# A change to a kernel

A Trainium2 kernel in raw Bass. Each change is traced through the code before it is run; then its result is given, and at the end why.

## The inputs

From the reference program:

~~~python
D_MODEL = 1024
BATCH = 1
SEQ = 256
DEPTH = 2
MEM_LEN = 256
EPS = 1e-6
MIX_WIDTH = D_MODEL
GROUP_WIDTH = MIX_WIDTH // 4
GLA_HEADS = 4
GLA_DV = GROUP_WIDTH // GLA_HEADS
GLA_DK = GLA_DV // 2
GLA_RANK = 16
GLA_TAU = 16.0
GLA_CHUNK = 64
POOL_WINDOWS = (2, 4, 8, 16)
POOL_GROUPS = len(POOL_WINDOWS)
POOL_CG = GROUP_WIDTH // POOL_GROUPS
DSA_HEADS = 4
DSA_DH = GROUP_WIDTH // DSA_HEADS
IDX_HEADS = 8
IDX_DIM = 32
DSA_TOPK_MAX = 256
DSA_QBLOCK = 128
SGU_GROUPS = 4
SGU_CHUNK = 128
SGU_CG = GROUP_WIDTH // SGU_GROUPS
REL_BUCKETS = 32
REL_MAX_DIST = 128
XA_HEADS = 4
XA_DH = 64
D_FF = 2816
N_EXPERTS = 8
TOP_K = 2
D_FF_EXPERT = 3584
IN_SPLITS = (
    GLA_HEADS * GLA_DK, GLA_HEADS * GLA_DK, GROUP_WIDTH, GROUP_WIDTH, GLA_RANK,
    GROUP_WIDTH,
    GROUP_WIDTH, GROUP_WIDTH, GROUP_WIDTH, IDX_HEADS * IDX_DIM, IDX_DIM, IDX_HEADS,
    2 * GROUP_WIDTH,
)
IN_WIDTH = sum(IN_SPLITS)
kernel_name = 'hybrid_parallel_group_block'
F32 = jnp.float32
~~~

The reference program's inputs, by name, type and shape:

~~~text
x: float32 [1, 256, 1024]
mem: float32 [1, 256, 1024]
rel_bias: float32 [32, 4]
final_norm: float32 [1024]
norm_mix: float32 [2, 1024]
w_in: float32 [2, 1024, 2616]
gla_wa2: float32 [2, 16, 128]
gla_ba: float32 [2, 128]
gla_norm: float32 [2, 256]
pool_w: float32 [2, 4, 64, 64]
pool_b: float32 [2, 4, 64]
pool_scale: float32 [2, 256]
sgu_ln_g: float32 [2, 256]
sgu_ln_b: float32 [2, 256]
sgu_w: float32 [2, 4, 128, 128]
sgu_b: float32 [2, 4, 128]
w_out: float32 [2, 1024, 1024]
norm_xa: float32 [2, 1024]
norm_mem: float32 [2, 1024]
xa_wq: float32 [2, 1024, 256]
xa_wkv: float32 [2, 1024, 512]
xa_wo: float32 [2, 256, 1024]
norm_ffn: float32 [2, 1024]
ffn_w1: float32 [1, 1024, 2816]
ffn_w3: float32 [1, 1024, 2816]
ffn_w2: float32 [1, 2816, 1024]
router: float32 [1, 1024, 8]
moe_w1: float32 [1, 8, 1024, 3584]
moe_w3: float32 [1, 8, 1024, 3584]
moe_w2: float32 [1, 8, 3584, 1024]
~~~

## The kernel

This version passes the check below. Parts that the changes do not touch are left out, as marked.

~~~python
import math
from contextlib import ExitStack
import numpy as np
import concourse.bass as bass
from concourse import mybir
P = 128
F32 = mybir.dt.float32
F32R = mybir.dt.float32r
I32 = mybir.dt.int32
U8 = mybir.dt.uint8
ALU = mybir.AluOpType
ACT = mybir.ActivationFunctionType
AX = mybir.AxisListType.X
SEQ, D, DEPTH, MEM = 256, 1024, 2, 256
TT = SEQ // P
KT = D // P
GW = 256
EPS = 1e-6
HEADS = 4
GLA_DK, GLA_DV, GLA_RANK, CHUNK = 32, 64, 16, 64
IDX_HEADS, IDX_DIM, TOPK = 8, 32, 64
DH = 64
WINDOWS = (2, 4, 8, 16)
PAD = 16
N_EXP, FE, FF = 8, 3584, 2816
BUCKETS, MAX_DIST = 32, 128
IN_W = 2616
RING = 7
LAYER_TURNS = 5
JOB_TURNS = 3
FC = 512
NCH = FE // FC
MAX_JOBS = N_EXP + 3
PIECE, NB = 1024, 4
QP = 4096 // PIECE
JOB_UNITS = [(1, 0), (3, 0)] + [x for c in range(1, NCH) for x in ((1, c), (3, c), (2, c - 1))] + [(2, NCH - 1)]
UNIT_OF = {x: u for u, x in enumerate(JOB_UNITS)}
JOB_PIECES = QP * len(JOB_UNITS)
FFN_TILES = (4, 3, 3, 3, 3, 3, 3)
FFN_PIECES = [x for f in range(FF // P) for x in ((1, f), (3, f), (2, f - 1)) if x[1] >= 0] + [(2, FF // P - 1)]
FFN_EARLY = 2
FFN_WHERE = [(c, k, n) for c, n in enumerate(FFN_TILES) for k in range(n)]
def after(unit):
    return QP * UNIT_OF[unit] + QP - 1 + NB
NEG, MARK, HALF = -3.0e38, -3.4e38, -3.2e38
C_AQ, C_AV, C_AG, C_LR, C_BU = 0, 256, 512, 768, 784
C_CQ, C_CK, C_CV, C_QI, C_KI, C_WI, C_UV = 1040, 1296, 1552, 1808, 2064, 2096, 2104
IN_UNITS = ((C_QI, C_UV), (0, 512), (C_AG, C_BU), (C_CQ, C_CV), (C_CV, C_QI), (C_BU, C_CQ), (C_UV, IN_W))
U_QI, U_A, U_AG, U_CQ, U_CV, U_BU, U_UV = range(7)
U_WKV, U_WOUT, U_WQ, U_WO = 0, 1, 5, 6
WOUT_ORDER = (1, 0, 3, 2)
R_MIX, R_XA, R_MEM, R_FFN, R_BA, R_PB, R_PS, R_SB, N_ROWS = 0, 8, 16, 24, 32, 33, 35, 37, 41
CONST = {}
# ... lines 54 to 58 left out
CONST_W = _at
def shape_constants():
# ... lines 61 to 63 left out
    def put(name, v):
        c[:, CONST[name][0]:CONST[name][1]] = v
# ... lines 66 to 80 left out
    gla = np.ascontiguousarray(np.tile(gla[:, None, :], (1, HEADS, 1)).reshape(P, HEADS * P)).astype(np.float32)
# ... lines 82 to 90 left out
def build(nc, A, out):
    ctx = ExitStack()
    with ctx:
        def sb(name, shape, dt=F32):
            return ctx.enter_context(nc.sbuf_tensor(name, shape, dt))
        def sem(name):
            return ctx.enter_context(nc.semaphore(name))
# ... lines 98 to 122 left out
        def over(name, shape):
            n = 4 * int(np.prod(shape[1:]))
            assert over.at + n <= over.end
            t = nc.alloc_sbuf_tensor_at(name, shape, F32R, offset=base + over.at, align_bytes=32)
            over.at += n
            return t
# ... lines 129 to 160 left out
        y_hi = nc.alloc_sbuf_tensor_at("y_hi", [P, 2, FC], F32R, offset=uvg_at, align_bytes=32)
        y_lo0 = nc.alloc_sbuf_tensor_at("y_lo0", [P, FC], F32R, offset=score_at, align_bytes=32)
        y_lo = [y_lo0, y_lo1]
        fa_lo = nc.alloc_sbuf_tensor_at("fa_lo", [P, 2, SEQ], F32R, offset=score_at, align_bytes=32)
        def cc(name, a=0, b=None):
            lo, hi = CONST[name]
            return cst[:, lo + a:hi if b is None else lo + b]
        ident = cc("ident")
        ps = [ctx.enter_context(nc.psum_tensor(f"bank{i}", [P, 512], F32)) for i in range(8)]
        def v3(t, a, b, x):
            return t[:, a:b].rearrange("p (x y) -> p x y", x=x)
        def xT(kt, bank0=0):
            return ps[bank0 + kt // 2][:, 256 * (kt % 2):256 * (kt % 2) + 256]
        def norm_no(layer, u):
            return (4, 1) if u == 0 else (3, 2 + u)
        def count(layer, no, each, off):
            if isinstance(no, int):
                return each * (no - 1) + off
            return layer * (each * no[0]) + (each * (no[1] - 1) + off)
# ... lines 180 to 213 left out
        j_gate = st[:, 76:78]
# ... lines 215 to 222 left out
        S = {n: sem(n) for n in names}
        arrived = [sem(f"arrived{i}") for i in range(RING)]
        slot_free = [sem(f"slot_free{i}") for i in range(RING)]
        GROUPS = ("qi", "ki", "a", "av", "lr", "ag", "logit", "q", "k", "cv", "bu", "uv0", "uv1", "kx", "vx", "y", "xq", "wout", "xout")
        ENDS = {"ki": (U_QI, 0), "av": (U_A, 0), "ag": (U_AG, 0), "k": (U_CQ, 0), "cv": (U_CV, 0), "bu": (U_BU, 0),
# ... lines 228 to 231 left out
        rev = nc.dram_tensor("bias_scratch", (HEADS, 384), F32, kind="Internal")
        block = ctx.enter_context(nc.Block())
        def chain(eng, s):
            n = [0]
            def link(ins):
                n[0] += 1
                ins.then_inc(s, 1)
                eng.wait_ge(s, n[0])
            def restart():
                n[0] = 0
                eng.sem_clear(s)
            return link, restart
        def rows(ap, n):
            return ap.rearrange("(r c) -> r c", c=P)
        def ffn_piece(i):
            w, f = FFN_PIECES[i]
            c, k, n = FFN_WHERE[f]
            u = 3 * c + (0, 2, 1)[w - 1]
            slot = ring[:, u % RING, :]
            weights = slot[:, k * D:k * D + D] if w == 2 else v3(slot, 0, KT * n * P, KT)[:, :, P * k:P * k + P]
            return u, k == 0, k == n - 1, weights
        def ffn_buf(bufs, i):
            return bufs[:, (i + NB - FFN_EARLY) % NB, :]
        def as_piece(w, buf):
            return buf if w == 2 else v3(buf, 0, PIECE, KT)
# ... lines 257 to 275 left out
                def unit(t, s, dst, src):
                    sp.wait_ge(slot_free[s], 1)
                    sp.wait_ge(slot_free[s], turn[t])
                    sp.dma_start(dst, src).then_inc(arrived[s], 16)
# ... lines 280 to 320 left out
            def job_loads(j, e):
                turns = [sp.snap(j * JOB_TURNS + (2 * LAYER_TURNS - 3 + t + 1)) for t in range(JOB_TURNS)]
                ex = bass.ds(e, 1)
                for u, (w, c) in enumerate(JOB_UNITS):
                    slot = ring[:, u % RING, :]
                    sp.wait_ge(slot_free[u % RING], 1)
                    sp.wait_ge(slot_free[u % RING], turns[u // RING])
                    if w == 2:
                        dst, src = v3(slot, 0, 4096, 4), A["moe_w2"][0, ex, FC * c:FC * c + FC, :]
                    else:
                        dst, src = v3(slot, 0, 4096, KT), A[f"moe_w{w}"][0, ex, :, FC * c:FC * c + FC]
                    sp.dma_start(dst, src.rearrange("e (k p) c -> p (e k) c", p=P)).then_inc(arrived[u % RING], 16)
# ... lines 333 to 349 left out
        def _(gp):
            link, restart = chain(gp, S["g_chain"])
            def take_wait():
                link(gp.tensor_tensor(tick[:, 0:1], tick[:, 1:2], tick[:, 1:2], ALU.add))
            link(gp.memset(tick[:, :], 0.0))
            link(gp.memset(eps[:, :], EPS))
            gp.memset(zeros[:, :], 0.0).then_inc(S["zeroed"], 1)
            gp.memset(pwbd[:, :, :], 0.0).then_inc(S["par_free"], 1)
            gp.wait_ge(S["zeroed"], 1)
            gp.wait_ge(S["bias_row"], 1)
            gp.dma_start(rev[:, :], gla[0:HEADS, 512:896]).then_inc(S["bias_rows"], 16)
            gp.wait_ge(S["bias_rows"], 16)
            for i2 in range(2):
                gp.dma_start(hank[i2][:, :, :], bass.AP(rev, 2 * i2 * 384, [[1, P], [384, 2], [1, 256]]))\
                  .then_inc(S["bias_hank"], 16)
            gp.wait_ge(S["loaded_mem"], 48)
            link(gp.tensor_copy(gmask[:, :], uvg[:, 1, :]))
            with gp.Fori(0, DEPTH) as layer:
                L1 = gp.snap(layer + 1)
                first, second = gp.snap(layer * 2 + 1), gp.snap(layer * 2 + 2)
                landed1 = gp.snap(layer * (16 * LAYER_TURNS) + 32)
                restart()
                gp.wait_ge(S["scored"], second)
                take_wait()
                gp.memset(r2[:, :], 0.0).then_inc(S["r2_zero"], 1)
                for t in (bu, pw1, pw2):
                    link(gp.memset(t[:, :, 0:PAD], 0.0))
                gp.wait_ge(S["pcol_done"], L1)
                gp.wait_ge(arrived[U_WKV], landed1)
                take_wait()
                for k in range(KT):
                    w = ring[:, U_WKV, 512 * k:512 * k + 512]
                    i = gp.tensor_scalar(w, w, pcol[:, R_MEM + k:R_MEM + k + 1], None, ALU.mult)
                i.then_inc(S["wkv_scaled"], 1)
                gp.wait_ge(g_ev["bu"], L1)
                t1 = slice(PAD, PAD + SEQ)
                def shifted(k):
                    return slice(PAD - k, PAD + SEQ - k)
                inv = v3(cc("inv"), 0, 512, 2)
                def mean_less_self(src, p0, m):
                    link(gp.tensor_tensor(src[p0:p0 + 64, m, t1], src[p0:p0 + 64, m, t1], inv[p0:p0 + 64, m, :],
                                          ALU.mult))
                    return gp.tensor_tensor(bu[p0:p0 + 64, m, t1], src[p0:p0 + 64, m, t1], bu[p0:p0 + 64, m, t1],
                                            ALU.subtract)
                link(gp.tensor_tensor(pw1[:, :, t1], bu[:, :, t1], bu[:, :, shifted(1)], ALU.add))
                link(gp.tensor_tensor(pw2[:, :, t1], pw1[:, :, t1], pw1[:, :, shifted(2)], ALU.add))
                link(mean_less_self(pw1, 0, 0))
                link(mean_less_self(pw2, 64, 0))
                link(gp.tensor_tensor(pw1[:, 1, t1], pw2[:, 1, t1], pw2[:, 1, shifted(4)], ALU.add))
                link(gp.tensor_tensor(pw2[:, 1, t1], pw1[:, 1, t1], pw1[:, 1, shifted(8)], ALU.add))
                link(mean_less_self(pw1, 0, 1))
                mean_less_self(pw2, 64, 1).then_inc(S["pool_out"], 1)
                gp.wait_ge(S["pool_out"], L1)
        @block.scalar
        def _(act):
            link, restart = chain(act, S["a_chain"])
            def root_mean(src, junk, t):
                link(act.activation(junk, src[:, t, :], ACT.Square, accum_out=ss[:, t:t + 1]))
                act.activation(rms[:, t:t + 1], ss[:, t:t + 1], ACT.Sqrt, bias=eps[:, :], scale=1.0 / D)\
                   .then_inc(S["rms_ready"], 1)
            def normed_out(layer, no, dst, g0, bank0=0):
                for b in (1, 3):
                    act.wait_ge(S["xT_ps"], count(layer, no, 4, 4 if g0 is None else b + 1))
                    for kt in (2 * b, 2 * b + 1):
                        i = act.activation(dst[:, kt, :], xT(kt, bank0), ACT.Copy,
                                           scale=1.0 if g0 is None else pcol[:, g0 + kt:g0 + kt + 1])
                i.then_inc(S["xT_a"], 1)
            act.wait_ge(S["zeroed"], 1)
            with act.Fori(0, DEPTH) as layer:
# ... lines 419 to 421 left out
                def group(name):
                    act.wait_ge(g_ps[name], ended[ENDS[name][1]] if name in ENDS else L1)
                def norm(u, g0, between=None):
                    for t in range(TT):
                        act.wait_ge(S["h_upd"], layer * 6 + (2 * u + t + 1))
                        root_mean(h, r2[:, 0:1024], t)
                    if between is not None:
                        between()
                    normed_out(layer, norm_no(layer, u), xnT, g0)
                restart()
                def out_of(name, dst, src, func=ACT.Copy):
                    group(name)
                    act.activation(dst, src, func).then_inc(g_ev[name], 1)
                def parameters():
                    act.wait_ge(S["pcol_ps"], L1)
                    act.activation(pcol[:, :], ps[3][:, 0:N_ROWS], ACT.Copy).then_inc(S["pcol_done"], 1)
                    act.wait_ge(S["pcol_done"], L1)
                norm(0, R_MIX, parameters)
                with act.If(layer < 1):
                    act.wait_ge(S["bias_ps"], 1)
                    act.activation(gla[0:HEADS, 512:896], ps[7][0:HEADS, 0:384], ACT.Copy).then_inc(S["bias_row"], 1)
                group("ki")
                for q in range(4):
# ... lines 445 to 458 left out
                act.wait_ge(S["ws_ps"], L1)
                act.activation(wsT[:, :, :], v3(ps[4], 0, 512, 4), ACT.Copy).then_inc(S["ws_done"], 1)
                out_of("a", gla[:, 0:512], ps[6][:, :])
                out_of("av", av[:, :, :], v3(ps[7], 0, 512, 2))
# ... lines 463 to 482 left out
                for q in range(4):
                    i = act.activation(qbd[32 * q:32 * q + 32, :, q, :],
                                       aqT[32 * q:32 * q + 32, :].rearrange("p (t i) -> p t i", t=2), ACT.Copy)
                i.then_inc(S["qbd_done"], 1)
                out_of("k", kT[:, :, :], v3(ps[4], 0, 512, 2))
                act.wait_ge(S["kd_ps"], L1)
                act.activation(kdr, v3(ps[2], 0, 256, 2), ACT.Copy).then_inc(S["kdr_done"], 1)
                out_of("bu", bu[:, :, PAD:PAD + SEQ], v3(ps[6], 0, 512, 2))
                out_of("uv0", uvg[:, 0, :], ps[7][:, :], ACT.Gelu_apprx_tanh)
# ... lines 492 to 508 left out
                act.wait_ge(S["pt1_ps"], L1)
                act.activation(pT_mix[1][:, 4:8, :], v3(ps[1], 0, 512, 4), ACT.Copy).then_inc(S["pt1_a"], 1)
                act.wait_ge(S["mt_ps"], L1)
                act.activation(mixT[:, 6:8, :], v3(ps[6], 0, 512, 2), ACT.Copy).then_inc(S["mt_a"], 1)
                norm(1, R_XA)
                out_of("xq", qT[:, :, :], v3(ps[4], 0, 512, 2))
# ... lines 515 to 522 left out
                for t in range(TT):
                    act.wait_ge(S["xpt_ps"], second if t else first)
                    act.activation(pT_x[t][:, 4:8, :], v3(ps[5 + 2 * t], 0, 512, 4), ACT.Copy)\
                       .then_inc(S["xpt_a"], 1)
                def split(i):
                    w = FFN_PIECES[i][0]
                    u, begins, _, weights = ffn_piece(i)
                    if begins:
                        act.wait_ge(arrived[u % RING], 16 * (3 + u // RING))
                    act.wait_ge(S["piece_free"], i + 1)
                    act.activation(as_piece(w, ffn_buf(w_hi, i)), weights, ACT.Copy).then_inc(S["hi_ready"], 1)
                def early():
                    with act.If(layer < 1):
                        act.wait_ge(g_ps["xout"], ENDS["xout"][1] + 2)
                        for i in range(FFN_EARLY):
                            split(i)
                norm(2, R_FFN, early)
                with act.If(layer < 1):
                    act.wait_ge(S["xT_v"], 4)
                    act.wait_ge(S["xT_a"], 4)
                    for k2 in range(2):
                        act.activation(x_hi[:, 4 * k2:4 * k2 + 4, :], xnT[:, 4 * k2:4 * k2 + 4, :], ACT.Copy)\
                           .then_inc(S["f_xh"], 1)
                    act.wait_ge(S["f_x"], 2)
                    def silu(f):
                        act.wait_ge(S["f_h"], f + 1)
                        act.activation(f_sil[:, f % 2, :], ps[f % 2][:, 0:256], ACT.Silu).then_inc(S["f_s"], 1)
                    for i in range(FFN_EARLY, len(FFN_PIECES)):
                        if i >= NB and FFN_PIECES[i - NB][0] == 3:
                            silu(FFN_PIECES[i - NB][1])
                        split(i)
                    silu(FF // P - 1)
            act.wait_ge(S["top_diff"], 1)
            act.activation(s_e, s_d, ACT.Exp).then_inc(S["top_exp"], 1)
            def gather_hi(n):
                act.wait_ge(S["j_gps"], n)
                for b in range(2):
                    i = act.activation(xg_hi[:, 4 * b:4 * b + 4, :], v3(ps[2 + b], 0, 512, 4), ACT.Copy)
                i.then_inc(S["j_gh"], 1)
            def yrow_out(n):
                act.wait_ge(S["j_yps"], n)
                for half in range(2):
                    i = act.activation(y_hi[:, half, :], ps[6 + half][:, :], ACT.Copy)
                i.then_inc(S["j_ya"], 1)
            def transposed(n):
                act.wait_ge(S["j_tps"], n)
                act.activation(at_hi[:, :, :], v3(ps[4], 0, 512, 4), ACT.Copy).then_inc(S["j_th"], 1)
            gather_hi(1)
            act.wait_ge(S["jobs_ready"], 1)
            n_jobs = act.value_load(tabi[0:1, 0:1], min_val=N_EXP, max_val=MAX_JOBS)
            with act.Fori(0, n_jobs) as j:
                cn = [act.snap(j * NCH + (c + 1)) for c in range(NCH)]
                j1, j2, pieces = act.snap(j + 1), act.snap(j + 2), act.snap(j * JOB_PIECES + len(FFN_PIECES))
                landed = [act.snap(j * (16 * JOB_TURNS) + 16 * (2 * LAYER_TURNS - 3 + t + 1)) for t in range(JOB_TURNS)]
                for i in range(JOB_PIECES):
                    if i == NB - 1:
                        yrow_out(j1)
                    for c in range(NCH):
                        if i == after((1, c)):
                            act.wait_ge(S["j_h1"], cn[c])
                            act.activation(j_sil[c % 2], ps[2 * (c % 2)][:, :], ACT.Silu).then_inc(S["j_s"], 1)
                        if c < NCH - 1 and i == after((1, c + 1)) + 1:
                            transposed(cn[c])
                    if i == JOB_PIECES - 1:
                        transposed(cn[NCH - 1])
                    u, q = i // QP, i % QP
                    if q == 0:
                        act.wait_ge(arrived[u % RING], landed[u // RING])
                    act.wait_ge(S["piece_free"], pieces + (i + 1))
                    act.activation(w_hi[:, i % NB, :], ring[:, u % RING, PIECE * q:PIECE * q + PIECE], ACT.Copy)\
                       .then_inc(S["hi_ready"], 1)
                gather_hi(j2)
            yrow_out(n_jobs + 1)
            act.wait_ge(S["j_cv"], n_jobs + 1)
            act.activation(st[:, 92:93], eps[:, :], ACT.Copy)
            restart()
            for t in range(TT):
                root_mean(h, xr[:, t, :], t)
        @block.vector
        def _(dve):
            link, restart = chain(dve, S["v_chain"])
            mult, add, sub, amax, amin = ALU.mult, ALU.add, ALU.subtract, ALU.max, ALU.min
            def inverse_mean(dst, src, n):
                link(dve.tensor_scalar(dst, src, 1.0 / n, EPS, mult, add))
                return dve.reciprocal(dst, dst)
            def factors(layer, no):
                for t in range(TT):
                    dve.wait_ge(S["rms_ready"], count(layer, no, 2, t + 1))
                    link(dve.reciprocal(rs[:, t:t + 1], rms[:, t:t + 1]))
                    dve.tensor_scalar(diag[:, t, :], ident, rs[:, t:t + 1], None, mult)\
                       .then_inc(S["diag_ready"], 1)
            def normed_out(layer, no, dst, g0, bank0=0):
                for b in (0, 2):
                    dve.wait_ge(S["xT_ps"], count(layer, no, 4, 4 if g0 is None else b + 1))
                    for kt in (2 * b, 2 * b + 1):
                        i = dve.tensor_scalar(dst[:, kt, :], xT(kt, bank0),
                                              1.0 if g0 is None else pcol[:, g0 + kt:g0 + kt + 1], None, mult)
                i.then_inc(S["xT_v"], 1)
            def add_rows(banks, t0=0):
                for k, b in enumerate(banks):
                    dst = h[:, t0 + k // 2, 512 * (k % 2):512 * (k % 2) + 512]
                    i = dve.tensor_tensor(dst, dst, ps[b][:, :], add)
                return i
            dve.wait_ge(S["loaded_h"], 32)
# ... lines 627 to 629 left out
            with dve.Fori(0, DEPTH) as layer:
# ... lines 631 to 633 left out
                def group(name):
                    dve.wait_ge(g_ps[name], ended[ENDS[name][1]] if name in ENDS else L1)
                par = dve.snap(layer * 144 + 144)
                def norm(u, g0, between=None):
                    factors(layer, norm_no(layer, u))
                    if between is not None:
                        between()
                    normed_out(layer, norm_no(layer, u), xnT, g0)
                def update(u, banks, ready):
                    dve.wait_ge(S["rows0_ps"], layer * 3 + (u + 1))
                    for t in range(TT):
                        if t:
                            ready()
                        add_rows(banks[2 * t:2 * t + 2], t).then_inc(S["h_upd"], 1)
                    dve.wait_ge(S["h_upd"], 8 if u == 2 else layer * 6 + (2 * u + 4))
                restart()
                def out_of(name, dst, src):
                    group(name)
                    dve.tensor_copy(dst, src).then_inc(g_ev[name], 1)
# ... lines 653 to 665 left out
                def score_and_take(t, n):
# ... lines 667 to 669 left out
                    for hh in range(IDX_HEADS):
                        i = dve.scalar_tensor_tensor(sc, rel[:, hh, 0:n], wis[:, t, hh:hh + 1], vis if hh == 0 else sc,
                                                     mult, add)
                        if hh < IDX_HEADS - 1:
                            link(i)
# ... lines 675 to 679 left out
                    link(dve.tensor_scalar(sc, sc, HALF, -1.0e30, ALU.is_gt, mult))
                    link(dve.tensor_tensor(sc, sc, vis, add))
                score_and_take(1, 256)
                score_and_take(0, P)
                out_of("lr", lrT, ps[4][0:GLA_RANK, 0:256])
                group("logit")
                dve.tensor_scalar(la, ps[6][:, 0:256], pcol[:, R_BA:R_BA + 1], None, add).then_inc(S["la_ready"], 1)
                dve.wait_ge(S["ls_ready"], L1)
                link(dve.scalar_tensor_tensor(la, la, 0.0, eb, amin, sub))
                dve.tensor_tensor_scan(bs, cc("reset"), la, 0.0, mult, add).then_inc(S["b_ready"], 1)
                dve.wait_ge(S["eb_ready"], L1)
                dve.scalar_tensor_tensor(aqT, aqT, float(GLA_DK ** -0.5), eb, mult, mult).then_inc(S["qe_ready"], 1)
# ... lines 692 to 752 left out
                for t, n in ((1, 256), (0, P)):
                    link(dve.tensor_tensor(lgm[t], bias[:, :, 256 - n:256],
                                           score[:, t, 0:n].unsqueeze(1).broadcast_to([P, HEADS, n]), add))
                    dve.wait_ge(S["lg_ps"], first if t else second)
                    for b in range(2):
                        bank = ps[4 + b if t else 6 + b]
                        link(dve.scalar_tensor_tensor(lgm[t][:, b:4:2, :], v3(bank, 0, 2 * n, 2), float(DH ** -0.5),
                                                      lgm[t][:, b:4:2, :], mult, add))
                    link(dve.tensor_reduce(s_mx[:, 4 * t:4 * t + 4], lgm[t], AX, amax))
                    dve.tensor_scalar(s_mx[:, 4 * t:4 * t + 4], s_mx[:, 4 * t:4 * t + 4], -1.0, None, mult)\
# ... lines 763 to 799 left out
                def split(i):
                    w = FFN_PIECES[i][0]
                    _, _, _, weights = ffn_piece(i)
                    dve.wait_ge(S["hi_ready"], i + 1)
                    dve.tensor_tensor(as_piece(w, ffn_buf(w_lo, i)), weights, as_piece(w, ffn_buf(w_hi, i)), sub)\
                       .then_inc(S["lo_ready"], 1)
                def early():
                    with dve.If(layer < 1):
                        for i in range(FFN_EARLY):
                            split(i)
                norm(2, R_FFN, early)
                with dve.If(layer < 1):
                    dve.wait_ge(S["xT_v"], 4)
                    for k2 in range(2):
                        ks = slice(4 * k2, 4 * k2 + 4)
                        dve.wait_ge(S["f_xh"], k2 + 1)
                        dve.tensor_tensor(x_lo[:, ks, :], xnT[:, ks, :], x_hi[:, ks, :], sub).then_inc(S["f_x"], 1)
                    def hidden(f):
                        dve.wait_ge(S["f_s"], f + 1)
                        link(dve.tensor_tensor(f_sil[:, f % 2, :], f_sil[:, f % 2, :], ps[f % 2][:, 256:512], mult))
                        link(dve.tensor_copy(fa_hi[:, f % 2, :], f_sil[:, f % 2, :]))
                        dve.tensor_tensor(fa_lo[:, f % 2, :], f_sil[:, f % 2, :], fa_hi[:, f % 2, :], sub)                           .then_inc(S["f_a"], 1)
                    for i in range(FFN_EARLY, len(FFN_PIECES)):
                        if i >= NB and FFN_PIECES[i - NB][0] == 3:
                            hidden(FFN_PIECES[i - NB][1])
                        split(i)
                    hidden(FF // P - 1)
                    update(2, (4, 5, 6, 7), lambda: dve.wait_ge(S["f_y"], 1))
            def slots_of(dst, j):
                for t in range(TT):
                    i = dve.tensor_scalar(dst[:, t, :], cc("iota"), jobt[:, t, 0, bass.ds(j, 1)], None, ALU.is_equal)
                return i
            def gather_lo(n):
                dve.wait_ge(S["j_gh"], n)
                for b in range(2):
                    i = dve.tensor_tensor(xg_lo[:, 4 * b:4 * b + 4, :], v3(ps[2 + b], 0, 512, 4),
                                          xg_hi[:, 4 * b:4 * b + 4, :], sub)
                i.then_inc(S["j_gl"], 1)
            def yrow_out(n):
                dve.wait_ge(S["j_ya"], n)
                for half in range(2):
                    i = dve.tensor_tensor(y_lo[half][:, :], ps[6 + half][:, :], y_hi[:, half, :], sub)
                i.then_inc(S["j_yv"], 1)
            def transposed(n):
                dve.wait_ge(S["j_th"], n)
                dve.tensor_tensor(at_lo[:, :, :], v3(ps[4], 0, 512, 4), at_hi[:, :, :], sub).then_inc(S["j_t"], 1)
            def combined(n):
                dve.wait_ge(S["j_c1"], n)
                for k in range(4):
                    dst = h[:, k // 2, 512 * (k % 2):512 * (k % 2) + 512]
                    i = dve.scalar_tensor_tensor(dst, ps[4 + k][:, :], j_gate[:, k // 2:k // 2 + 1], dst, mult, add)
                i.then_inc(S["j_cv"], 1)
            restart()
            scf = score[:, :, :].rearrange("p a b -> p (a b)")
            def r3(i):
                return v3(scf, 16 * i, 16 * i + 16, 2)
            lg, eq, k1, lg2, k2, sel, gate, pos, tmp = (r3(i) for i in range(9))
            best = [scf[:, 160 + 2 * i:162 + 2 * i] for i in range(4)]
            def rep(v):
                return v.unsqueeze(2).broadcast_to([P, TT, N_EXP])
            def per_tile(v):
                return v.unsqueeze(1).broadcast_to([P, TT, N_EXP])
# ... lines 862 to 866 left out
            def first_best(src, top, first, hot1):
                link(dve.tensor_reduce(top, src, AX, amax))
                link(dve.tensor_tensor(eq, src, rep(top), ALU.is_equal))
                link(dve.tensor_tensor(eq, eq, per_tile(cc("erev")), mult))
                link(dve.tensor_reduce(first, eq, AX, amax))
                link(dve.tensor_tensor(hot1, eq, rep(first), ALU.is_equal))
            first_best(lg, best[0], best[1], k1)
            link(dve.scalar_tensor_tensor(lg2, k1, NEG, lg, mult, add))
            first_best(lg2, best[2], best[3], k2)
            dve.tensor_tensor(s_d, best[2], best[0], sub).then_inc(S["top_diff"], 1)
            dve.tensor_tensor(sel, k1, k2, add).then_inc(S["sel_ready"], 1)
            dve.wait_ge(S["top_exp"], 1)
            link(dve.tensor_scalar(s_g[:, 0:2], s_e, 1.0, None, add))
            link(dve.reciprocal(s_g[:, 0:2], s_g[:, 0:2]))
            link(dve.tensor_tensor(s_g[:, 2:4], s_e, s_g[:, 0:2], mult))
            link(dve.tensor_tensor(k1, k1, rep(s_g[:, 0:2]), mult))
            link(dve.tensor_tensor(k2, k2, rep(s_g[:, 2:4]), mult))
            link(dve.tensor_tensor(gate, k1, k2, add))
            dve.wait_ge(S["sel_ready"], 1)
            dve.wait_ge(S["rank_ps"], 1)
            link(dve.scalar_tensor_tensor(pos, sel, 1000.0, v3(ps[5], 0, 16, 2), mult, add))
            link(dve.tensor_scalar(pos, pos, 1000.0, None, sub))
            link(dve.memset(jobt[:, :, 0, MAX_JOBS:], -1.0))
            link(dve.memset(jobt[:, :, 1, MAX_JOBS:], 0.0))
# ... lines 891 to 895 left out
            link(dve.tensor_scalar(over, ps[5][:, 16:24], float(P), None, ALU.is_gt))
            link(dve.tensor_tensor_scan(upto, cc("ones", 0, 8), over, 0.0, mult, add))
            for x in range(MAX_JOBS - N_EXP):
                link(dve.scalar_tensor_tensor(pick, upto, float(x + 1), over, ALU.is_equal, mult))
                for k, src in ((0, pos), (1, gate)):
                    link(dve.tensor_tensor(tmp, src, per_tile(pick), mult))
                    link(dve.tensor_reduce(cnt[:, 0:2], tmp, AX, add))
                    link(dve.tensor_scalar(jobt[:, :, k, N_EXP + x:N_EXP + x + 1], cnt[:, 0:2].unsqueeze(2),
                                           float(-P if k == 0 else 0), None, add))
                link(dve.tensor_tensor(one, pick, cc("eidx"), mult))
                link(dve.tensor_reduce(cnt[:, 3 + x:4 + x], one, AX, add))
            link(dve.tensor_scalar(cnt[:, 2:3], upto[:, 7:8], float(N_EXP), None, add))
            dve.tensor_copy(tabi[0:1, 0:4], cnt[0:1, 2:6]).then_inc(S["jobs_ready"], 1)
            gather_lo(1)
            dve.wait_ge(S["jobs_ready"], 1)
            n_jobs = dve.value_load(tabi[0:1, 0:1], min_val=N_EXP, max_val=MAX_JOBS)
            link(dve.memset(j_gate, 0.0))
            dve.tensor_copy(hotT[:, :, :], v3(zeros, 0, 256, 2)).then_inc(S["j_gt"], 1)
            with dve.Fori(0, n_jobs) as j:
                cn = [dve.snap(j * NCH + (c + 1)) for c in range(NCH)]
                j1, j2, pieces = dve.snap(j + 1), dve.snap(j + 2), dve.snap(j * JOB_PIECES + len(FFN_PIECES))
                for i in range(JOB_PIECES):
                    if i == NB - 1:
                        yrow_out(j1)
                    for c in range(NCH):
                        if i == after((3, c)):
                            dve.wait_ge(S["j_s"], cn[c])
                            dve.wait_ge(S["j_h3"], cn[c])
                            dve.tensor_tensor(j_act, j_sil[c % 2], ps[2 * (c % 2) + 1][:, :], mult).then_inc(S["j_a"], 1)
                        if c < NCH - 1 and i == after((1, c + 1)) + 1:
                            transposed(cn[c])
                    if i == after((3, 0)):
                        combined(j1)
                        dve.wait_ge(S["j_cv"], j1)
                        dve.tensor_copy(j_gate.unsqueeze(2), jobt[:, :, 1, bass.ds(j, 1)])
                        slots_of(hot_now, j)
                        slots_of(hot, j1).then_inc(S["j_g"], 1)
                    if i == JOB_PIECES - 1:
                        transposed(cn[NCH - 1])
                    u, q = i // QP, i % QP
                    dve.wait_ge(S["hi_ready"], pieces + (i + 1))
                    dve.tensor_tensor(w_lo[:, i % NB, :], ring[:, u % RING, PIECE * q:PIECE * q + PIECE],
                                      w_hi[:, i % NB, :], sub).then_inc(S["lo_ready"], 1)
                gather_lo(j2)
                dve.wait_ge(S["j_gtps"], j1)
                dve.tensor_copy(hotT[:, :, :], v3(ps[5], 0, 256, 2)).then_inc(S["j_gt"], 1)
            yrow_out(n_jobs + 1)
            combined(n_jobs + 1)
            dve.wait_ge(S["j_cv"], n_jobs + 1)
            dve.memset(st[:, 95:96], 0.0)
            restart()
            dve.wait_ge(S["loaded_fnorm"], 16)
            for t in range(TT):
                dve.wait_ge(S["rms_ready"], 14 + t + 1)
                link(dve.reciprocal(rs[:, t:t + 1], rms[:, t:t + 1]))
                dve.scalar_tensor_tensor(xr[:, t, :], h[:, t, :], rs[:, t:t + 1], fnorm, mult, mult)\
                   .then_inc(S["fin"], 1)
        @block.tensor
        def _(pe):
            mm = pe.matmul
            def transposes(layer, no, src, bank0=0):
                for t in range(TT):
                    pe.wait_ge(S["diag_ready"], count(layer, no, 2, t + 1))
                    for kt in range(KT):
                        if not isinstance(no, int) and t == 0 and kt == KT - 2:
                            pe.wait_ge(S["pcol_done"], layer + 1)
                        i = mm(xT(kt, bank0)[:, P * t:P * t + P], src[:, t, P * kt:P * kt + P], diag[:, t, :],
                               start=True, stop=True)
                        if t and kt % 2:
                            i.then_inc(S["xT_ps"], 1)
                pe.wait_ge(S["xT_v"], count(layer, no, 1, 1))
                pe.wait_ge(S["xT_a"], count(layer, no, 1, 1))
            def on_features(dst, w, src=xnT):
                for k in range(KT):
                    i = mm(dst, w[:, k, :], src[:, k, :], start=k == 0, stop=k == KT - 1)
                return i
            def on_tokens(dst, w, t, src=xnT):
                for k in range(KT):
                    i = mm(dst, src[:, k, P * t:P * t + P], w[:, k, :], start=k == 0, stop=k == KT - 1)
                return i
            pe.wait_ge(S["loaded_cst"], 16)
            pe.wait_ge(S["loaded_h"], 32)
            for s in range(RING):
                pe.sem_inc(slot_free[s], 1)
            for _ in range(NB - 1):
                pe.sem_inc(S["piece_free"], 1)
            def split_products(i, steps, ends, rows0=False):
# ... lines 983 to 994 left out
            with pe.Fori(0, DEPTH) as layer:
# ... lines 996 to 999 left out
                def w_in(u):
                    lo, hi = IN_UNITS[u]
                    return v3(ring[:, u, :], 0, KT * (hi - lo), KT)
# ... lines 1003 to 1020 left out
                def dots(t, n):
                    for hh in range(IDX_HEADS):
                        r0 = 32 * (hh % 4)
                        c0 = 256 * (hh // 4)
                        i = mm(ps[hh % 4][:, c0:c0 + n], qiT[r0:r0 + 32, hh // 4, P * t:P * t + P],
                               kiT[r0:r0 + 32, 0:n], start=True, stop=True, tile_position=(r0, 0))
                    return i
# ... lines 1028 to 1138 left out
                def attend(t, n, keys, banks, name):
                    for hh in range(HEADS):
                        r0 = 64 * (hh % 2)
                        c0 = n * (hh // 2)
                        i = mm(ps[banks + hh % 2][:, c0:c0 + n], qT[r0:r0 + 64, hh // 2, P * t:P * t + P],
                               keys[r0:r0 + 64, hh // 2, 0:n], start=True, stop=True)
                    i.then_inc(S[name], 1)
                def values(dst, pT, vals, t, tiles):
                    for hh in range(HEADS):
                        for k in range(tiles):
                            i = mm(dst[:, 64 * hh:64 * hh + 64], pT[:, tiles * hh + k, :],
                                   vals[:, k, 64 * hh:64 * hh + 64], start=k == 0, stop=k == tiles - 1)
                    return i
# ... lines 1152 to 1170 left out
                def transpose_rows(bank, src):
                    for k in range(2):
                        for t in range(TT):
                            c0 = 256 * k + P * t
                            i = pe.transpose(ps[bank][:, c0:c0 + P], src[:, t, P * k:P * k + P], ident)
                    return i
# ... lines 1177 to 1188 left out
                for i4, m in enumerate(WOUT_ORDER):
# ... lines 1190 to 1192 left out
                    for t in range(TT):
                        for k in range(2):
                            for half in range(2):
                                i = mm(ps[2 * t + half][:, :], mixT[:, 2 * m + k, P * t:P * t + P],
                                       w[:, k, 512 * half:512 * half + 512],
                                       start=i4 == 0 and k == 0, stop=i4 == 3 and k == 1)
                        if i4 == 3 and t == 0:
# ... lines 1200 to 1226 left out
                for t in range(TT):
                    for half in range(2):
                        for k in range(2):
                            i = mm(ps[4 + 2 * t + half][:, :], oxT[:, k, P * t:P * t + P],
                                   w[:, k, 512 * half:512 * half + 512], start=k == 0, stop=k == 1)
                    if t == 0:
                        i.then_inc(S["rows0_ps"], 1)
# ... lines 1234 to 1270 left out
            def gather(n):
                pe.wait_ge(S["j_g"], n)
                for kt in range(KT):
                    for t in range(TT):
                        i = mm(ps[2 + kt // 4][:, P * (kt % 4):P * (kt % 4) + P], xr[:, t, P * kt:P * kt + P],
                               hot[:, t, :], start=t == 0, stop=t == TT - 1)
                i.then_inc(S["j_gps"], 1)
            gather(1)
            for half in range(2):
                for q in range(2):
                    i = mm(ps[6 + half][:, 256 * q:256 * q + 256], zeros[:, 0:P], zeros[:, :], start=True, stop=True)
            i.then_inc(S["j_yps"], 1)
            def combine(n):
                pe.wait_ge(S["j_gt"], n)
                pe.wait_ge(S["j_yv"], n)
                for half in range(2):
                    for t in range(TT):
                        mm(ps[4 + 2 * t + half][:, :], hotT[:, t, :], y_hi[:, half, :], start=True, stop=False)
                        i = mm(ps[4 + 2 * t + half][:, :], hotT[:, t, :], y_lo[half][:, :], start=False, stop=True)
                i.then_inc(S["j_c1"], 1)
            pe.wait_ge(S["jobs_ready"], 1)
            n_jobs = pe.value_load(tabi[0:1, 0:1], min_val=N_EXP, max_val=MAX_JOBS)
            with pe.Fori(0, n_jobs) as j:
                cn = [pe.snap(j * NCH + (c + 1)) for c in range(NCH)]
                j1, j2, pieces = pe.snap(j + 1), pe.snap(j + 2), pe.snap(j * JOB_PIECES + len(FFN_PIECES))
                def products(w, c):
                    u = UNIT_OF[w, c]
                    for q in range(QP):
                        i = QP * u + q
                        pe.wait_ge(S["lo_ready"], pieces + (i + 1))
                        hi, lo = w_hi[:, i % NB, :], w_lo[:, i % NB, :]
                        steps = []
                        for part in range(2):
                            if w == 2:
                                dst, xh, xl = ps[6 + part], at_hi[:, q, :], at_lo[:, q, :]
                                opens, closes = c == 0 and q == 0, c == NCH - 1 and q == QP - 1
                            else:
                                k = 2 * q + part
                                dst, xh, xl = ps[2 * (c % 2) + (w == 3)], xg_hi[:, k, :], xg_lo[:, k, :]
                                opens, closes = k == 0, k == KT - 1
                            cols = slice(FC * part, FC * part + FC)
                            steps.append((dst[:, :], xh, xl, hi[:, cols], lo[:, cols], opens, closes))
                        ins = split_products(i, steps, u % RING if q == QP - 1 else None)
                    return ins
                def transpose_act(c):
                    pe.wait_ge(S["j_a"], cn[c])
                    for f in range(4):
                        i = pe.transpose(ps[4][:, P * f:P * f + P], j_act[:, P * f:P * f + P], ident)
                    i.then_inc(S["j_tps"], 1)
                pe.wait_ge(S["j_gl"], j1)
                products(1, 0).then_inc(S["j_h1"], 1)
                products(3, 0).then_inc(S["j_h3"], 1)
                combine(j1)
                for c in range(1, NCH):
                    products(1, c).then_inc(S["j_h1"], 1)
                    if c == 1:
                        pe.wait_ge(S["j_cv"], j1)
                    transpose_act(c - 1)
                    products(3, c).then_inc(S["j_h3"], 1)
                    pe.wait_ge(S["j_t"], cn[c - 1])
                    products(2, c - 1)
                transpose_act(NCH - 1)
                for t in range(TT):
                    i = pe.transpose(ps[5][:, P * t:P * t + P], hot_now[:, t, :], ident)
                i.then_inc(S["j_gtps"], 1)
                gather(j2)
                pe.wait_ge(S["j_t"], cn[NCH - 1])
                products(2, NCH - 1).then_inc(S["j_yps"], 1)
            combine(n_jobs + 1)
INPUTS = ("x", "mem", "rel_bias", "final_norm", "norm_mix", "w_in", "gla_wa2", "gla_ba", "gla_norm", "pool_w", "pool_b",
          "pool_scale", "sgu_ln_g", "sgu_ln_b", "sgu_w", "sgu_b", "w_out", "norm_xa", "norm_mem", "xa_wq", "xa_wkv",
          "xa_wo", "norm_ffn", "ffn_w1", "ffn_w3", "ffn_w2", "router", "moe_w1", "moe_w3", "moe_w2")
def kernel(**inputs):
    import numpy as _np
    import concourse.bacc as _bacc
    from concourse import mybir as _mybir
    from concourse.bass_utils import run_bass_kernel_spmd as _run
    nc = _bacc.Bacc("TRN2", target_bir_lowering=False, num_devices=1)
# ... lines 1349 to 1351 left out
    aps = {name: nc.dram_tensor(f"in_{name}", a.shape, _mybir.dt.from_np(a.dtype), kind="ExternalInput").ap()
           for name, a in arrays.items()}
    out = nc.dram_tensor("out", arrays["x"].shape, _mybir.dt.from_np(arrays["x"].dtype), kind="ExternalOutput").ap()
# ... lines 1355 to 1358 left out
~~~

## The check

Each version is built for the chip and then run in the instruction-level simulator with its race detector on. The run must end, and the outputs must be finite and agree with the reference within bounds. A version can fail by a data race, a semaphore race, a deadlock, NaN or inf, wrong values, a read of memory that it has not written, or a refusal by the build. The simulator fills memory that was never written with NaN and refuses most reads of bytes that still belong to an earlier tile.

## Change 1, to the kernel above

~~~diff
--- before.py
+++ after.py
@@ -559,11 +559,9 @@
                 for b in range(2):
                     i = act.activation(xg_hi[:, 4 * b:4 * b + 4, :], v3(ps[2 + b], 0, 512, 4), ACT.Copy)
                 i.then_inc(S["j_gh"], 1)
-            def yrow_out(n):
-                act.wait_ge(S["j_yps"], n)
-                for half in range(2):
-                    i = act.activation(y_hi[:, half, :], ps[6 + half][:, :], ACT.Copy)
-                i.then_inc(S["j_ya"], 1)
+            def yrow_out(j, half):
+                act.wait_ge(S["j_yps"], j + 1)
+                act.activation(y_hi[:, half, :], ps[6 + half][:, :], ACT.Copy).then_inc(S["j_ya"], 1)
             def transposed(n):
                 act.wait_ge(S["j_tps"], n)
                 act.activation(at_hi[:, :, :], v3(ps[4], 0, 512, 4), ACT.Copy).then_inc(S["j_th"], 1)
@@ -575,8 +573,8 @@
                 j1, j2, pieces = act.snap(j + 1), act.snap(j + 2), act.snap(j * JOB_PIECES + len(FFN_PIECES))
                 landed = [act.snap(j * (16 * JOB_TURNS) + 16 * (2 * LAYER_TURNS - 3 + t + 1)) for t in range(JOB_TURNS)]
                 for i in range(JOB_PIECES):
-                    if i == NB - 1:
-                        yrow_out(j1)
+                    if i in (NB - 1, NB):
+                        yrow_out(j, i - (NB - 1))
                     for c in range(NCH):
                         if i == after((1, c)):
                             act.wait_ge(S["j_h1"], cn[c])
@@ -592,11 +590,14 @@
                     act.activation(w_hi[:, i % NB, :], ring[:, u % RING, PIECE * q:PIECE * q + PIECE], ACT.Copy)\
                        .then_inc(S["hi_ready"], 1)
                 gather_hi(j2)
-            yrow_out(n_jobs + 1)
-            act.wait_ge(S["j_cv"], n_jobs + 1)
+            for half in range(2):
+                yrow_out(n_jobs, half)
+            act.wait_ge(S["j_cv"], n_jobs * 2 + 1)
             act.activation(st[:, 92:93], eps[:, :], ACT.Copy)
             restart()
             for t in range(TT):
+                if t:
+                    act.wait_ge(S["j_cv"], n_jobs * 2 + 2)
                 root_mean(h, xr[:, t, :], t)
         @block.vector
         def _(dve):
@@ -835,19 +836,17 @@
                     i = dve.tensor_tensor(xg_lo[:, 4 * b:4 * b + 4, :], v3(ps[2 + b], 0, 512, 4),
                                           xg_hi[:, 4 * b:4 * b + 4, :], sub)
                 i.then_inc(S["j_gl"], 1)
-            def yrow_out(n):
-                dve.wait_ge(S["j_ya"], n)
-                for half in range(2):
-                    i = dve.tensor_tensor(y_lo[half][:, :], ps[6 + half][:, :], y_hi[:, half, :], sub)
-                i.then_inc(S["j_yv"], 1)
+            def yrow_out(j, half):
+                dve.wait_ge(S["j_ya"], j * 2 + (half + 1))
+                dve.tensor_tensor(y_lo[half][:, :], ps[6 + half][:, :], y_hi[:, half, :], sub).then_inc(S["j_yv"], 1)
             def transposed(n):
                 dve.wait_ge(S["j_th"], n)
                 dve.tensor_tensor(at_lo[:, :, :], v3(ps[4], 0, 512, 4), at_hi[:, :, :], sub).then_inc(S["j_t"], 1)
-            def combined(n):
-                dve.wait_ge(S["j_c1"], n)
-                for k in range(4):
-                    dst = h[:, k // 2, 512 * (k % 2):512 * (k % 2) + 512]
-                    i = dve.scalar_tensor_tensor(dst, ps[4 + k][:, :], j_gate[:, k // 2:k // 2 + 1], dst, mult, add)
+            def combined(j, t):
+                dve.wait_ge(S["j_c1"], j * 2 + (t + 1))
+                for half in range(2):
+                    dst = h[:, t, 512 * half:512 * half + 512]
+                    i = dve.scalar_tensor_tensor(dst, ps[4 + 2 * t + half][:, :], j_gate[:, t:t + 1], dst, mult, add)
                 i.then_inc(S["j_cv"], 1)
             restart()
             scf = score[:, :, :].rearrange("p a b -> p (a b)")
@@ -915,8 +914,8 @@
                 cn = [dve.snap(j * NCH + (c + 1)) for c in range(NCH)]
                 j1, j2, pieces = dve.snap(j + 1), dve.snap(j + 2), dve.snap(j * JOB_PIECES + len(FFN_PIECES))
                 for i in range(JOB_PIECES):
-                    if i == NB - 1:
-                        yrow_out(j1)
+                    if i in (NB - 1, NB):
+                        yrow_out(j, i - (NB - 1))
                     for c in range(NCH):
                         if i == after((3, c)):
                             dve.wait_ge(S["j_s"], cn[c])
@@ -924,14 +923,15 @@
                             dve.tensor_tensor(j_act, j_sil[c % 2], ps[2 * (c % 2) + 1][:, :], mult).then_inc(S["j_a"], 1)
                         if c < NCH - 1 and i == after((1, c + 1)) + 1:
                             transposed(cn[c])
-                    if i == after((3, 0)):
-                        combined(j1)
-                        dve.wait_ge(S["j_cv"], j1)
+                    for t in range(TT):
+                        if i == after((3, 0)) + t:
+                            combined(j, t)
+                    if i == after((3, 0)) + TT:
+                        dve.wait_ge(S["j_cv"], j * 2 + 2)
                         dve.tensor_copy(j_gate.unsqueeze(2), jobt[:, :, 1, bass.ds(j, 1)])
                         slots_of(hot_now, j)
+                    if i == after((3, 0)) + TT + 1:
                         slots_of(hot, j1).then_inc(S["j_g"], 1)
-                    if i == JOB_PIECES - 1:
-                        transposed(cn[NCH - 1])
                     u, q = i // QP, i % QP
                     dve.wait_ge(S["hi_ready"], pieces + (i + 1))
                     dve.tensor_tensor(w_lo[:, i % NB, :], ring[:, u % RING, PIECE * q:PIECE * q + PIECE],
@@ -939,9 +939,11 @@
                 gather_lo(j2)
                 dve.wait_ge(S["j_gtps"], j1)
                 dve.tensor_copy(hotT[:, :, :], v3(ps[5], 0, 256, 2)).then_inc(S["j_gt"], 1)
-            yrow_out(n_jobs + 1)
-            combined(n_jobs + 1)
-            dve.wait_ge(S["j_cv"], n_jobs + 1)
+            for half in range(2):
+                yrow_out(n_jobs, half)
+            for t in range(TT):
+                combined(n_jobs, t)
+            dve.wait_ge(S["j_cv"], n_jobs * 2 + 2)
             dve.memset(st[:, 95:96], 0.0)
             restart()
             dve.wait_ge(S["loaded_fnorm"], 16)
@@ -1280,14 +1282,14 @@
                 for q in range(2):
                     i = mm(ps[6 + half][:, 256 * q:256 * q + 256], zeros[:, 0:P], zeros[:, :], start=True, stop=True)
             i.then_inc(S["j_yps"], 1)
-            def combine(n):
-                pe.wait_ge(S["j_gt"], n)
-                pe.wait_ge(S["j_yv"], n)
-                for half in range(2):
-                    for t in range(TT):
+            def combine(j):
+                pe.wait_ge(S["j_gt"], j + 1)
+                pe.wait_ge(S["j_yv"], j * 2 + 2)
+                for t in range(TT):
+                    for half in range(2):
                         mm(ps[4 + 2 * t + half][:, :], hotT[:, t, :], y_hi[:, half, :], start=True, stop=False)
                         i = mm(ps[4 + 2 * t + half][:, :], hotT[:, t, :], y_lo[half][:, :], start=False, stop=True)
-                i.then_inc(S["j_c1"], 1)
+                    i.then_inc(S["j_c1"], 1)
             pe.wait_ge(S["jobs_ready"], 1)
             n_jobs = pe.value_load(tabi[0:1, 0:1], min_val=N_EXP, max_val=MAX_JOBS)
             with pe.Fori(0, n_jobs) as j:
@@ -1320,14 +1322,16 @@
                 pe.wait_ge(S["j_gl"], j1)
                 products(1, 0).then_inc(S["j_h1"], 1)
                 products(3, 0).then_inc(S["j_h3"], 1)
-                combine(j1)
+                combine(j)
                 for c in range(1, NCH):
                     products(1, c).then_inc(S["j_h1"], 1)
                     if c == 1:
-                        pe.wait_ge(S["j_cv"], j1)
+                        pe.wait_ge(S["j_cv"], j * 2 + 1)
                     transpose_act(c - 1)
                     products(3, c).then_inc(S["j_h3"], 1)
                     pe.wait_ge(S["j_t"], cn[c - 1])
+                    if c == 1:
+                        pe.wait_ge(S["j_cv"], j * 2 + 2)
                     products(2, c - 1)
                 transpose_act(NCH - 1)
                 for t in range(TT):
@@ -1336,7 +1340,7 @@
                 gather(j2)
                 pe.wait_ge(S["j_t"], cn[NCH - 1])
                 products(2, NCH - 1).then_inc(S["j_yps"], 1)
-            combine(n_jobs + 1)
+            combine(n_jobs)
 INPUTS = ("x", "mem", "rel_bias", "final_norm", "norm_mix", "w_in", "gla_wa2", "gla_ba", "gla_norm", "pool_w", "pool_b",
           "pool_scale", "sgu_ln_g", "sgu_ln_b", "sgu_w", "sgu_b", "w_out", "norm_xa", "norm_mem", "xa_wq", "xa_wkv",
           "xa_wo", "norm_ffn", "ffn_w1", "ffn_w3", "ffn_w2", "router", "moe_w1", "moe_w3", "moe_w2")
~~~

### Trace

1. Hunks in order.
 - ACT `yrow_out(j, half)`: one copy of ps[6+half] into `y_hi[:, half]`, with one `j_ya` increment per half.
 - ACT job loop: the halves run at i = 3 and i = 4 (NB = 4).
 - ACT tail: two halves, `j_cv` waits at 2n+1 and 2n+2.
 - DVE `yrow_out(j, half)`: `y_lo[half]`, with one `j_yv` per half. DVE `combined(j, t)`: two banks per t, one `j_cv` per t.
 - DVE job loop: halves at 3 and 4; combined at `after((3, 0)) + t`; `j_gate` and `hot_now` at +2; `hot` and `j_g` at +3. The two lines `if i == JOB_PIECES - 1:` / `transposed(cn[NCH - 1])` are removed.
 - DVE tail: same split.
 - PE `combine(j)`: t outermost, one `j_c1` per t.
 - PE loop: `j_cv` waits at 2j+1 before `transpose_act(0)` and 2j+2 before `products(2, 0)`.
 - PE tail: `combine(n_jobs)`.

2. Constants. NCH = 3584/512 = 7, JOB_UNITS has 2 + 18 + 1 = 21 units, QP = 4, so JOB_PIECES = 84. `after(unit)` = 4·U + 7. UNIT_OF[(1,0)] = 0, (3,0) = 1, (1,1) = 2, (3,1) = 3, (2,0) = 4. Hence `after((1,0))` = 7, `after((3,0))` = 11, `after((1,1)) + 1` = 16.

3. Are the split y rows ordered? In job 0, ACT at i = 3 waits `j_yps` ≥ 1, which the zero matmuls give, and copies ps[6], making `j_ya` 1. At i = 4 it copies ps[7], making `j_ya` 2. DVE waits 1 then 2, so each `y_lo[half]` subtraction follows its `y_hi` half. PE `combine` waits `j_yv` ≥ 2, so both halves have been read out of ps[6] and ps[7] before it overwrites those banks. In a later job j, the increments give 2j+1 and 2j+2, as waited. Overwriting `y_hi` needs the previous combine finished: ACT waits `j_yps` ≥ j+1, incremented by a later PE matmul. In order.

4. Does the new combine order leave a bank unguarded? For t = 0, PE writes banks 4 and 5 and increments `j_c1` to 2j+1; for t = 1, banks 6 and 7 and 2j+2. DVE `combined(j, 0)` reads ps[4] and ps[5] after 2j+1, while PE may be writing 6 and 7: different banks. Then `transpose_act(0)` writes ps[4] behind `j_cv` ≥ 2j+1, and `products(2, 0)` writes 6 and 7 behind `j_cv` ≥ 2j+2. The next writer of ps[5] is the `hot_now` transpose much later. Every bank has its wait.

5. Could the staggered DVE steps block PE before they are due? DVE at i = 11 first makes `j_act` (`j_s` 1, `j_h3` 1), then waits `j_c1` ≥ 1. PE reaches `combine` after pieces 0 to 7, whose `lo_ready` increments are already issued by then, and `j_yv` = 2 came at i = 4. At i = 12 DVE waits `j_c1` ≥ 2; at i = 13 `j_cv` ≥ 2, so `j_gate` is not overwritten under its readers. PE needs only `lo_ready` up to piece 11 for `products(1, 1)`, then `j_cv` ≥ 1 and `j_a` ≥ 1. PE's `products(3, 1)` covers pieces 12 to 15, and its `products(2, 0)` waits `j_cv` ≥ 2. No cycle arises here.

6. Are `hot_now` and `hot` safe? `hot_now` was read in the previous job by the PE transpose that raises `j_gtps`, which DVE awaited. `hot` was read by `gather`, whose `j_gps` precedes `j_gh`, awaited in `gather_lo`. `j_g` now sits on the last `hot` write at i = 14, which follows the `hot_now` writes in the strict FIFO of VectorE.

7. What did the removed `transposed(cn[NCH - 1])` supply? The surviving DVE line is `if c < NCH - 1 and i == after((1, c + 1)) + 1: transposed(cn[c])`. It fires for c = 0..5 only. The largest index, for c = 5, uses `after((1, 6)) + 1`; UNIT_OF[(1,6)] = 2 + 15 = 17, giving 76, within 84. So the count is six `j_t` increments per job, none for c = 6.
 ACT keeps its own call at i = 83, so `at_hi` for c = 6 is written and `j_th` reaches 7, but no DVE instruction writes the matching `at_lo`.

8. Who waits for the seventh? PE in job 0, after `transpose_act(6)`, the `hot_now` transposes and `gather(j2)`: `pe.wait_ge(S["j_t"], cn[NCH - 1])`, with cn[6] = 0·7 + 7 = 7. `j_t` stands at 6. The only printed increment of `j_t` is inside DVE `transposed`.

9. Could DVE supply it from job 1? DVE finishes job 0: pieces 80 to 83 need `hi_ready`, which ACT gives when `piece_free` allows. These are the pieces of `products(2, 6)`; four buffers are available once pieces 76 to 79 are consumed by `products(2, 5)`, so DVE passes. `gather_lo(2)` needs `j_gh` 2, from `j_gps` 2, which PE raised before its wait. `j_gtps` ≥ 1 is met. DVE enters job 1 and needs `hi_ready` for its piece 0. That buffer is i % 4 = 0, held by piece 80, which PE has not consumed, so ACT's `piece_free` wait blocks there (the increment sits in `split_products`, partly left out). Even without that, at i = 3 DVE waits `j_ya` ≥ 3, ACT waits `j_yps` ≥ 2, and `j_yps` 2 is raised only by `products(2, NCH - 1)`, which stands behind the stuck wait. The next `transposed` is at i = 16, beyond both. The cycle closes: PE on DVE, DVE on ACT, ACT on PE.

10. Is it reached on every run? `n_jobs` has min_val N_EXP = 8, so job 0 always runs. Before that point the race questions are closed above; ACT's seventh `at_hi` write follows `j_tps` 7, itself after `products(2, 5)` in PE order. The tail hunks (`n_jobs * 2 + 1`, then + 2) are never reached.

11. Weighing. The split into halves and rows is consistently counted and guarded. The dropped DVE call for the last chunk leaves `j_t` at 6 against a wait for 7 in the first job, on every schedule. The stale `at_lo` never gets to yield wrong values, since PE stops before it reads. The forecast is a hang in job 0.

Verdict before the run: it deadlocks (chance of passing: 2 in 100).

### Result

The version deadlocked.

~~~text
DeadlockException: Deadlock detected!
simulate(): machine quiescent with 7 timeline(s) still parked — deadlock:
  Core 0: ACT waits for PE, PE waits for DVE, DVE waits for ACT.
  The program has branches, so an instruction said to be still to come may never run.
  Core 0: ACT is stuck at I-1570 (Activation, kernel.py:590): piece_free (Sem204) is 149 and must be >= 150. PE I-5032 (Matmult, kernel.py:988) adds 1 on each pass of its loop, and PE is stuck in that loop at I-5847; 83 more instructions would add to it.
  Core 0: PE is stuck at I-5847 (RegisterAlu, just before kernel.py:988): j_t (Sem189) is 6 and must be >= 7. DVE I-2562 (TensorTensor, kernel.py:844) adds 1 on each pass of its loop, and DVE is stuck in that loop at I-2874; 5 more instructions would add to it.
  Core 0: DVE is stuck at I-2874 (TensorTensor, kernel.py:937): hi_ready (Sem202) is 149 and must be >= 150. ACT I-1164 (Activation, kernel.py:590) adds 1 on each pass of its loop, and ACT is stuck in that loop at I-1570; 83 more instructions would add to it.
  Core 0: SP is stuck at I-364 (DMACopy, kernel.py:332): slot_free6 (Sem231) is 10 and must be >= 11. PE I-5311 (Matmult, kernel.py:988) adds 1 on each pass of its loop, and PE is stuck in that loop at I-5847; 2 more instructions would add to it.
  Core 0: PL is stuck at I-5914 (EventSemaphore): barrier_Pool_Activation_PE_DVE_SP_gather (Sem96) is 0 and must be >= 4. SP I-5911 (Drain, just after kernel.py:347) would add 1, but comes 112 instructions after I-364, where SP is stuck; 3 more instructions would add to it.
~~~

## Trying a fix

Steps 7 and 8 found it: `j_t` is 6, PE needs 7. Step 9 places the other stops too late: 150 = 66 + 84 is piece 83 of job 0, where ACT lacks `piece_free` and DVE lacks `hi_ready`. The seventh `transposed` must precede DVE's wait there.

~~~diff
--- before.py
+++ after.py
@@ -933,4 +933,6 @@
                     if i == after((3, 0)) + TT + 1:
                         slots_of(hot, j1).then_inc(S["j_g"], 1)
+                    if i == JOB_PIECES - 1:
+                        transposed(cn[NCH - 1])
                     u, q = i // QP, i % QP
                     dve.wait_ge(S["hi_ready"], pieces + (i + 1))
~~~

At i = 83 DVE writes the last `at_lo` before it waits for `hi_ready`. ACT likewise calls `transposed` before its `piece_free` wait, so `j_t` reaches 7, PE consumes piece 80 and the ring moves. The new risk is code never reached before: later jobs and the tail. Their paired counts, 2j + 1 and 2j + 2 for `j_ya`, `j_yv`, `j_c1` and `j_cv`, agree on every engine, so a second fault is unlikely. Chance of passing: 95 in 100.

The patched version passed the check.

The pass confirms that the missing `transposed` call was the fault, and that the later jobs and the split tail end with correct values; no chip ran it. The patch is a cure: it restores the `at_lo` write as well as the count. It takes back only the deletion of the two lines, and the split into halves and rows stays. No hunk was tested alone. No other printed place needs the same mend.

## Why change 1 failed

The deciding rule comes from the code: a wait needs as many increments as it asks for, and they must not stand behind that wait's own consequences. Before the change, the special case for the last chunk stood ahead of DVE's `hi_ready` wait and kept both. A chip would hang too, since the next printed increment of `j_t` comes from DVE in job 1, behind the `hi_ready` wait that it cannot pass; the Trainium skill's page on debugging hangs names unsatisfiable waits as a cause.

The trace in hindsight. Steps 7 and 8 decided it.

Step 9 is false in where the other engines stop. "four buffers are available once pieces 76 to 79 are consumed" overlooks the start value: `for _ in range(NB - 1)` gives 3, so with piece 79 consumed ACT can go only to piece 82. "DVE finishes job 0" and "DVE enters job 1" are therefore false, and ACT never reaches `gather_hi(j2)`. The cycle it names is still the reported one. Step 9 leaned on the partly omitted `split_products`.

The failing run could not test the tail counts; the patched version ran through them and passed.

To carry over. When a change splits, moves or removes steps of a loop, count each semaphore's increments against the waits on it, and see that the increments a wait needs do not themselves stand behind that wait, looking especially at a last-chunk call that stands outside the general condition. Take the semaphore's start value into the count before saying where each engine stops.
